# A change to a kernel

A Trainium2 kernel in Tile. Each change is traced through the code before it is run; then its result is given, and at the end why.

## The inputs

From the reference program:

~~~python
D_MODEL = 2048
BATCH = 1
SEQ = 256
DEPTH = 1
CHUNK = 64
Q_BLOCK = 128
EPS = 1e-6
DN_HEADS = 8
DN_DK = 128
DN_DV = 128
CONV_K = 4
FOX_HEADS = 8
FOX_DH = 128
DN_QK = DN_HEADS * DN_DK
DN_V = DN_HEADS * DN_DV
FOX_W = FOX_HEADS * FOX_DH
MIX_WIDTH = DN_V + FOX_W
CONV_CH = 2 * DN_QK + DN_V
IN_SIZES = (DN_QK, DN_QK, DN_V, DN_V, DN_HEADS, DN_HEADS, FOX_W, FOX_W, FOX_W, FOX_HEADS)
IN_WIDTH = 2 * DN_QK + 2 * DN_V + 2 * DN_HEADS + 3 * FOX_W + FOX_HEADS
N_GROUPS = 4
EXPERTS_PER_GROUP = 8
TOP_K = 2
D_EXPERT = 512
kernel_name = 'hybrid_deltanet_fox_hmoe_block'
_drawn_inputs = setup_inputs
def setup_inputs(seed: int = 0) -> dict:
    key = jax.random.key(seed)
    ks = jax.random.split(key, 24)
    f32 = jnp.float32
    L, D = DEPTH, D_MODEL
    nrm = lambda k_, shape, fan: jax.random.normal(k_, shape, f32) * (fan ** -0.5)
    dt = jax.random.uniform(ks[8], (L, DN_HEADS), f32, 0.001, 0.1)
    return {
        'x': jax.random.normal(ks[0], (BATCH, SEQ, D), f32),
        'c': jax.random.normal(ks[1], (BATCH, D), f32),
        'w_ada': nrm(ks[2], (L, D, 6 * D), D),
        'b_ada': 0.01 * jax.random.normal(ks[3], (L, 6 * D), f32),
        'norm1_g': 1.0 + 0.01 * jax.random.normal(ks[4], (L, D), f32),
        'w_in': nrm(ks[5], (L, D, IN_WIDTH), D),
        'conv_w': nrm(ks[6], (L, CONV_K, CONV_CH), CONV_K),
        'a_log': jnp.log(jax.random.uniform(ks[7], (L, DN_HEADS), f32, 1.0, 16.0)),
        'dt_bias': dt + jnp.log(-jnp.expm1(-dt)),
        'dn_onorm_g': 1.0 + 0.01 * jax.random.normal(ks[9], (L, DN_DV), f32),
        'fox_f_bias': jax.random.uniform(ks[10], (L, FOX_HEADS), f32, 1.0, 3.0),
        'w_out': nrm(ks[11], (L, MIX_WIDTH, D), MIX_WIDTH),
        'norm2_g': 1.0 + 0.01 * jax.random.normal(ks[12], (L, D), f32),
        'w_router_group': nrm(ks[13], (L, D, N_GROUPS), D),
        'b_router_group': 0.01 * jax.random.normal(ks[14], (L, N_GROUPS), f32),
        'w_router_expert': nrm(ks[15], (L, D, N_GROUPS * EXPERTS_PER_GROUP), D),
        'b_router_expert': 0.01 * jax.random.normal(ks[16], (L, N_GROUPS * EXPERTS_PER_GROUP), f32),
        'w1': nrm(ks[17], (L, N_GROUPS, EXPERTS_PER_GROUP, D, D_EXPERT), D),
        'w3': nrm(ks[18], (L, N_GROUPS, EXPERTS_PER_GROUP, D, D_EXPERT), D),
        'w2': nrm(ks[19], (L, N_GROUPS, EXPERTS_PER_GROUP, D_EXPERT, D), D_EXPERT),
        'final_g': 1.0 + 0.01 * jax.random.normal(ks[20], (D,), f32),
    }
def setup_inputs(seed=0):
    import zlib
    import numpy as np
    out = dict(_drawn_inputs(seed))
    spreads = {}
    factors = {'norm1_g': 3.947,
     'dn_onorm_g': 2.68,
     'norm2_g': 3.351,
     'b_router_group': 32.671,
     'b_router_expert': 3.198,
     'final_g': 32.804}
    for name, (base, spread) in spreads.items():
        noise = np.random.default_rng([zlib.crc32(name.encode()), seed]).standard_normal(out[name].shape)
        drawn = base * np.exp(spread * noise) if base else spread * noise
        out[name] = __import__('jax').numpy.asarray(drawn.astype(out[name].dtype))
    for name, factor in factors.items():
        out[name] = (out[name] * factor).astype(out[name].dtype)
    return out
~~~

## The kernel

This version passes the check below. Parts that the changes do not touch are left out, as marked.

~~~python
from contextlib import ExitStack
import concourse.bass as bass
import concourse.tile as tile
from concourse import mybir
from concourse._compat import with_exitstack
F32 = mybir.dt.float32
FR = mybir.dt.float32r
BF = mybir.dt.bfloat16
I32 = mybir.dt.int32
AF = mybir.ActivationFunctionType
OP = mybir.AluOpType
AX = mybir.AxisListType
PSUM = bass.MemoryType.PSUM
P = 128
D = 2048
T = 256
NJ = D // P
IN_W = 7192
ADA_W = 6 * D
NE = 32
DE = 512
EPS = 1e-6
BIG = 1.0e30
SLOTS = 64
RB = 6
RC = 5
WB = 5
LW1 = 2
MP = (2, 2, 1, 1, 1, 1, 0)
ARB = 3
ALAG = 1
AB = 4
R1 = 4
PRI = 400
AE = 2
AA = 1
LP = (0,)
NF = 2
AY = 4
AHEAD = 2
ADA_GAP = -8
C_STEP = 2.8
C_HEAD = 0.27
NS = 10
KQ = 4
MAN = 0
MAN1 = 1
YO = 4
YR = 3
C_INIT = 0.0
ORDER = (0, 1, 2, 3, 4, 5, 6)
JORD = (0, 1, 2, 3)
DB = 4
SY = 1
YD = 4
CB = 2
HP = 1
AC = (1024, 128)
OVP = 8
SA = 1
YF = 3
OY = 4
CAP = SLOTS
O_QA, O_KA, O_VA, O_ZA, O_AB, O_QB, O_KB, O_VB, O_F = 0, 1024, 2048, 3072, 4096, 4112, 5136, 6160, 7184
C_ID, C_STR, C_IO, C_STK, C_TRI, C_NEG, C_FOX, C_LEV = 0, 128, 256, 320, 352, 480, 608, 992
C_LATE, C_W = 320, 992 + 4 * 128
def shape_constants():
# ... lines 68 to 84 left out
    k[:, C_IO:C_IO + 64] = c
    return k
V_C, V_N1, V_CW, V_SH, V_SC, V_W = 0, 16, 32, 128, 144, 160
S_DT, S_AL, S_FB, S_RG, S_RE, S_DN, S_W = 0, 8, 16, 24, 28, 60, 188
@with_exitstack
def block_kernel(ctx: ExitStack, tc: tile.TileContext, x, w_ada, w_in, w_out, w_router, w1, w3, w2,
                 vecs, rows, small, consts, out, dbg=None):
    nc = tc.nc
    dbg = dbg or {}
    def dump(name, ap):
        if name in dbg:
            nc.gpsimd.dma_start(dbg[name], ap)
    cp = ctx.enter_context(tc.tile_pool(name="cp", bufs=1))
    V = cp.tile([P, V_W], F32, name="V")
    SM = cp.tile([P, S_W], F32, name="SM")
    KC = cp.tile([P, C_LATE], F32, name="KC")
    MOD = cp.tile([P, 3, 512], F32, name="MOD")
# ... lines 102 to 105 left out
    ones = cp.tile([P, P], F32, name="ones")
    nc.vector.memset(ones, 1.0)
    nhalf = cp.tile([P, 16], F32, name="nhalf")
    nc.gpsimd.memset(nhalf, -0.5)
    phalf = cp.tile([P, 16], F32, name="phalf")
    nc.gpsimd.memset(phalf, 0.5)
    nc.gpsimd.memset(MOD, 0.0)
    hst = ExitStack()
    hpool = hst.enter_context(tc.tile_pool(name="hpool", bufs=1, side="right"))
    wst = ExitStack()
    fst = ExitStack()
    fm = fst.enter_context(tc.tile_pool(name="fm", bufs=1))
    fr = fst.enter_context(tc.tile_pool(name="fr", bufs=1))
    fw = fst.enter_context(tc.tile_pool(name="fw", bufs=1))
    ps_acc = wst.enter_context(tc.tile_pool(name="ps_acc", bufs=4, space=PSUM))
    ps_ada = wst.enter_context(tc.tile_pool(name="ps_ada", bufs=1, space=PSUM))
    front = ExitStack()
    ps_s = front.enter_context(tc.tile_pool(name="ps_s", bufs=3, space=PSUM))
    kp = front.enter_context(tc.tile_pool(name="kp", bufs=1))
    pst1 = ExitStack()
    p1 = pst1.enter_context(tc.tile_pool(name="p1", bufs=1))
    def slot(name, dt=F32):
        return fm.tile([P, 1024], dt, name=name, tag="s4", bufs=NS)
    K = kp.tile([P, C_W - C_LATE], F32, name="K")
    def kc(c0, n):
        return K[:, c0 - C_LATE:c0 - C_LATE + n]
    triu = kc(C_TRI, P)
    xq = [[slot("xq") for u in range(2)] for t in range(2)]
# ... lines 134 to 136 left out
    nc.scalar.dma_start(K, consts[:, C_LATE:])
    nc.scalar.dma_start(SM, small.partition_broadcast(P))
    nc.gpsimd.dma_start(MOD[0:P:32], rows[:, 0:3])
    S2 = cp.tile([P, NJ], F32, name="S2")
    sc_t = cp.tile([P, NJ], F32, name="sc_t")
# ... lines 142 to 144 left out
    cbc = p1.tile([P, NJ, 32], F32, name="cbc")
    nc.vector.tensor_copy(cbc, sc_t[:, :, None].to_broadcast([P, NJ, 32]))
    def rsq(dst, ss, scale, n, e=nhalf):
        nc.gpsimd.tensor_scalar(dst, ss, scale, EPS, op0=OP.mult, op1=OP.add)
        nc.gpsimd.tensor_tensor(dst, dst, e[:, :n], op=OP.pow)
    dummy = fw.tile([P, 1024], F32, name="dummy", tag="wL", bufs=3)
    ssx = cp.tile([P, 2], F32, name="ssx")
    ssp = cp.tile([P, 2, 2], F32, name="ssp")
    for t in range(2):
        for u in range(2):
            nc.scalar.activation(dummy, xq[t][u], AF.Square, accum_out=ssp[:, t, u:u + 1])
    nc.vector.tensor_reduce(ssx, ssp, axis=AX.X, op=OP.add)
    rx = cp.tile([P, 2], F32, name="rx")
# ... lines 158 to 162 left out
    def x_transpose(j):
        pt = ps_s.tile([P, T], F32, name="pt", tag="s")
        for t in range(2):
            nc.tensor.transpose(pt[:, t * P:(t + 1) * P], xq[t][j // 8][:, j % 8 * P:(j % 8 + 1) * P], ident)
        nc.scalar.activation(xT[j // 4][:, j % 4], pt, AF.Copy)
    w_ada_r = w_ada.rearrange("(j p) c -> p j c", p=P)
    def ada_load(g, n, q):
        wt = p1.tile([P, 4, 512], F32, name="mt", tag="mt", bufs=R1)
        c0 = g * D + n * 512
        nc.sync.dma_start(wt, w_ada_r[:, 4 * q:4 * q + 4, c0:c0 + 512])
        return wt
    M1 = cp.tile([P, 2, NJ], F32, name="M1")
    hH = hpool.tile([P, NJ, T], FR, name="hH")
    hL = hpool.tile([P, NJ, T], FR, name="hL")
    def ada_dve(wt, acc, q):
        for i in range(4):
            j = 4 * q + i
            if j == 0:
                nc.vector.tensor_scalar(acc, wt[:, i], sc_t[:, j:j + 1], None, op0=OP.mult)
            else:
                nc.vector.scalar_tensor_tensor(acc, wt[:, i], sc_t[:, j:j + 1], acc, op0=OP.mult, op1=OP.add)
    def mod_T(n):
        ps = ps_ada.tile([P, 512], F32, name="ada", tag="ada")
        mrow = p1.tile([P, 512], F32, name="mrow", tag="mrow", bufs=2)
        arow = p1.tile([P, 512], F32, name="arow", tag="arow", bufs=2)
# ... lines 188 to 200 left out
    def mod_fin(n):
        src = rows_1[n]
        pt = ps_s.tile([P, 2, 4], F32, name="ptm", tag="s")
        for k, row, sel in ((1, src[0], kc(C_STK, 1)), (0, src[1], ones[:, 0:1])):
            for b in range(4):
                nc.tensor.matmul(pt[:, k, b:b + 1], row[:, b * P:(b + 1) * P], sel, start=True, stop=True)
# ... lines 207 to 211 left out
        for j in range(4 * n, 4 * n + 4):
            hf = p1.tile([P, T], F32, name="hf", tag="hf", bufs=3)
# ... lines 214 to 221 left out
    def ada_get():
        g, j, u = ada_todo.pop(0)
        wt = fp.tile([P, 1024], F32, name="at", tag="at", bufs=ARB)
        clock[1] += 1.455
        nc.sync.dma_start(wt, w_ada[j * P:(j + 1) * P, g * D + u * 1024:g * D + (u + 1) * 1024])
        ada_got.append((g, j, u, wt))
    def ada_use():
        g, j, u, wt = ada_got.pop(0)
        if j == 0 and u == 0:
            aacc[g] = fp.tile([P, 2048], F32, name="aacc", tag="aacc", bufs=1)
# ... lines 232 to 247 left out
        if j == NJ - 1 and u == 1:
            lazy.append(ada_sum(g, aacc[g]))
    def ada_some(k):
        for _ in range(k):
            if ada_todo:
                ada_get()
            if len(ada_got) > ALAG or (ada_got and not ada_todo):
                ada_use()
    def ada_sum(g, acc):
        for _ in range(AY):
            yield 1
        ps = ps_ada.tile([P, 512], F32, name="ada2", tag="ada")
        for i in range(4):
            nc.tensor.matmul(ps[32 * i:32 * i + 32], ones[:, 0:32], acc[:, i * 512:(i + 1) * 512],
                             start=True, stop=True, tile_position=(0, 32 * i))
        m = MOD[:, mod_col[g]]
        nc.vector.tensor_tensor(m, ps, m, op=OP.add)
        if g == 3:
            nc.gpsimd.dma_start(S2, m[0:P:32].rearrange("i (q j) -> i q j", j=NJ))
            nc.gpsimd.dma_start(m[0:P:32], rows[:, 3])
        done.add(("ada", g))
    w_in_r = w_in.rearrange("(j p) c -> p j c", p=P)
# ... lines 270 to 272 left out
    def pump():
        if urgent and next(urgent[0], None) is None:
            urgent.pop(0)
        while len(active) < NF:
            ready = [h for h in heads if all(k in done for k in h[0])]
            if not ready:
                break
            heads.remove(ready[0])
            active.append(ready[0][1])
        for _ in range(min(HP, len(active))):
            g = active.pop(0)
            r = next(g, None)
            if r is not None:
                active.append(g)
                clock[0] += r
        for g in list(lazy):
            if next(g, None) is None:
                lazy.remove(g)
    def drain_urgent():
        while urgent:
            pump()
    def wait_for(*keys):
        while not all(k in done for k in keys):
            yield 0
# ... lines 297 to 306 left out
    def w_load():
        src, c0, j0 = w_todo.pop(0)
        raw = fr.tile([P, 2, 512], F32, name="wr", tag="wr", bufs=WB)
        clock[1] += 1.455
        nc.sync.dma_start(raw, src[:, j0:j0 + 2, c0:c0 + 512])
        w_raw.append((j0, raw))
    def w_next():
        while len(w_ready) <= AHEAD and (w_raw or w_todo):
# ... lines 315 to 317 left out
            H = fw.tile([P, 2, 512], FR, name="wH", tag="wH", bufs=AHEAD + 1)
            L = fw.tile([P, 2, 512], FR, name="wL", tag="wL", bufs=AHEAD + 1)
# ... lines 320 to 324 left out
            w_count[0] += 1
            w_ready.append((j0, H, L))
        return w_ready.pop(0)
    def acc_pair(pool, tag):
        return [pool.tile([P, 512], F32, name="acc", tag=tag) for _ in range(2)]
    def halves(a, form):
        if form == "B":
            return a
        a = [u.rearrange("p (b t) -> p b t", b=2) for u in a]
        return [a[b // 2][:, b % 2] for b in range(4)]
    def step(acc, form, lh, ll, first, last, before=None):
        acc = halves(acc, form)
        for _ in range(2):
# ... lines 338 to 353 left out
    def ada_n():
        while ada_todo and clock[1] + 2.9 * ADA_GAP < clock[0]:
            g, j, u = ada_todo[0]
            if j == 0 and u == 0 and g != 2 and ("ada", ada_prev[g]) not in done:
                if ada_got:
                    ada_use()
                return
            ada_some(1)
    ada_prev = {4: 2, 3: 4, 5: 3}
    def ada_finish(g):
        while ("ada", g) not in done:
            if ada_todo and ada_todo[0][0] == g or ada_got and ada_got[0][0] == g:
                ada_some(1)
            pump()
    hHb = [hH[:, 4 * b:4 * b + 4] for b in range(4)]
    hLb = [hL[:, 4 * b:4 * b + 4] for b in range(4)]
    def proj(form, lh=None, ll=None, before=None):
        acc = acc_pair(ps_acc, "acc")
        for q in range(4):
            step(acc, form, lh or hHb, ll or hLb, 0, NJ - 1, before)
            ada_n()
        drain_urgent()
        return halves(acc, form)
    wab = p1.tile([P, NJ, 32], F32, name="wab")
    nc.gpsimd.memset(wab, 0.0)
    order = ExitStack()
    order.enter_context(tc.manual_schedule(engines={mybir.EngineType.PE}))
    acc_k = acc_pair(ps_acc, "acc")
    rot = [acc_pair(ps_acc, "acc"), acc_pair(ps_s, "s")]
    spill = {}
    def spilled(name, c, b, acc):
        form = "T" if c < 3 else "B"
        step(acc, form, hHb, hLb, 4 * b, 4 * b + 3)
        if b == 0:
            spill[name] = slot("spill")
        for u in range(2):
            sl = spill[name][:, u * 512:(u + 1) * 512]
            if b == 0:
                nc.scalar.activation(sl, acc[u], AF.Copy)
            else:
                nc.vector.tensor_tensor(sl, sl, acc[u], op=OP.add)
    early = ("k", "q", "v", "z0", "z1", "vb0", "vb1")
    for _ in mod_T(0):
# ... lines 397 to 401 left out
    for b in range(3):
# ... lines 403 to 414 left out
        if b == 1:
            nc.gpsimd.dma_start(wab[:, :, 0:16], w_in_r[:, :, O_AB:O_AB + 16])
            nc.gpsimd.dma_start(wab[:, :, 16:24], w_in_r[:, :, O_F:O_F + 8])
    order.close()
    b_now[0] = 3
    gp = ps_s.tile([P, T], F32, name="gp", tag="s")
# ... lines 421 to 425 left out
    gs = kp.tile([P, T], F32, name="gs")
    nc.scalar.activation(gs, gp, AF.Copy)
    pst1.close()
    fp = front.enter_context(tc.tile_pool(name="fp", bufs=1, reuse_waits="tile"))
    mixH, mixL = [None] * 4, [None] * 4
    def mix(i):
        for m in (mixH, mixL):
            if m[i // 4] is None:
                m[i // 4] = slot("mix", FR).rearrange("p (h t) -> p h t", h=4)
        return mixH[i // 4][:, i % 4], mixL[i // 4][:, i % 4]
    dnh = fp.tile([P, P], F32, name="dnh")
    beta = fp.tile([P, 2, 8], F32, name="beta")
    gl = fp.tile([P, 2, 32], F32, name="gl")
    lf = fp.tile([P, 2, 32], F32, name="lf")
    ngc = fp.tile([P, 2, 8], F32, name="ngc")
    gx = fp.tile([P, 8], F32, name="gx")
    grow = fp.tile([32, 2, T], F32, name="grow")
    s_count = [0]
    def s_tile(shape, name):
        s_count[0] += 1
        if s_count[0] % 4 == 0 and SA:
            return ps_ada.tile(shape, F32, name=name, tag="ada")
        return ps_s.tile(shape, F32, name=name, tag="s")
    def gates():
# ... lines 450 to 454 left out
        G = fp.tile([P, 2, 32], F32, name="G")
        nc.vector.tensor_copy(G, gq)
        W = fp.tile([P, 2, 16], F32, name="W")
# ... lines 458 to 462 left out
        E1 = fp.tile([P, 2, 16], F32, name="E1")
        E2 = fp.tile([P, 2, 16], F32, name="E2")
        E3 = fp.tile([P, 2, 16], F32, name="E3")
        al = fp.tile([P, 8], F32, name="al")
        eb = fp.tile([P, 2, 8], F32, name="eb")
# ... lines 468 to 485 left out
        for _ in range(8):
# ... lines 487 to 494 left out
        pr = s_tile([P, 2, T], "pr")
# ... lines 496 to 503 left out
    def head_data(name, w, bufs):
        return fp.tile([P, w, T], F32, name=name, tag=name, bufs=bufs)
    def conv_silu(ps, blk, dst):
        acc = fp.tile([P, T], F32, name="cacc", tag="cacc", bufs=CB)
        cw = V[:, V_CW:V_CW + 96]
        nc.scalar.activation(acc, ps, AF.Copy, scale=cw[:, 72 + blk:73 + blk])
        for s in range(1, 4):
            tap = (3 - s) * 24 + blk
            nc.vector.scalar_tensor_tensor(acc[:, s:], ps[:, :T - s], cw[:, tap:tap + 1], acc[:, s:],
                                           op0=OP.mult, op1=OP.add)
        th = fp.tile([P, T], F32, name="cth", tag="cth", bufs=2)
        nc.scalar.activation(th, acc, AF.Tanh, scale=0.5)
        nc.vector.scalar_tensor_tensor(dst, th, 1.0, acc, op0=OP.add, op1=OP.mult)
    live = {"kq": 0, "dec": 0, "vT": 0}
    def head_tile(got, i, name, shape, bufs):
        if i not in got:
            while live[name] >= bufs:
                yield 0
            live[name] += 1
            got[i] = fp.tile(shape, F32, name=name, tag=name, bufs=bufs)
    kqs, vts = {}, {}
    def kq_tile(i):
        return head_tile(kqs, i, "kq", [P, 2, T], KQ)
    def conv_gen(acc, blk, gr, which, key):
        for h in range(4):
            i = 4 * gr + h
            if which < 2:
                yield from kq_tile(i)
                dst = kqs[i][:, which]
            else:
                yield from head_tile(vts, i, "vT", [P, T], 4)
                dst = vts[i]
            conv_silu(acc[h], blk + h, dst)
            yield 1
        done.add(key)
    gz = {}
    def z_gen(gr):
        for t in range(2):
            g = spill[f"z{gr}"][:, t * 512:(t + 1) * 512].rearrange("p (h d) -> p h d", h=4)
            gz[gr, t] = g
            for u in range(2):
                zs = g[:, 2 * u:2 * u + 2]
                th = fp.tile([P, 2, P], F32, name="zth", tag="cth", bufs=2)
                nc.scalar.activation(th, zs, AF.Tanh, scale=0.5)
                nc.vector.scalar_tensor_tensor(th, th, 1.0, zs, op0=OP.add, op1=OP.mult)
                nc.gpsimd.tensor_tensor(zs, th, dnh[:, None, :].to_broadcast([P, 2, P]), op=OP.mult)
                yield 1
        done.add(("z", gr))
    def dn_group(gr):
        ss = fp.tile([P, 4, 2, 2], F32, name="ss", tag="ss", bufs=2)
        vs = fp.tile([P, 4, 2], F32, name="vs", tag="vs", bufs=2)
        br2 = fp.tile([P, 4, 2], F32, name="br2", tag="br2", bufs=2)
        sqs = fp.tile([P, 4, 2], F32, name="sqs", tag="sqs", bufs=2)
        sq2 = fp.tile([P, 4, 2], F32, name="sq2", tag="sq2", bufs=2)
        def norms():
            yield from wait_for("gates", ("kq", gr, 0), ("kq", gr, 1))
            for h in range(4):
# ... lines 561 to 564 left out
                sq = fp.tile([P, P], F32, name="sq", tag="sq", bufs=1)
                for w in range(2):
                    for t in range(2):
                        nc.scalar.activation(sq, pt[:, w, t], AF.Square, accum_out=ss[:, h, w, t:t + 1])
                yield 1
            nc.gpsimd.tensor_scalar(ss, ss, 1.0, 4.0 * EPS, op0=OP.mult, op1=OP.add)
            rr = fp.tile([P, 4, 2, 2], F32, name="rr", tag="rr", bufs=2)
# ... lines 572 to 581 left out
            done.add(("norm", gr))
        urgent.append(norms())
        lazy.append(dn_pre(gr, br2))
        for h in range(4):
            heads.append(([("inv", gr), ("kq", gr, 2)], dn_head(gr, gr * 4 + h, vs[:, h], sqs[:, h], sq2[:, h], h)))
    dcs, inv = {}, {}
    def dec_tile(i):
        yield from head_tile(dcs, i, "dec", [P, 6, P], DB)
    def blk(i):
        return kc(C_LEV + i * P, P)[:, None, :].to_broadcast([P, 2, P])
    def dn_pre(gr, br2s):
        yield from wait_for("gates", ("norm", gr))
        A = fp.tile([64, 16, 16], F32, name="A16", tag="A16", bufs=1)
        X = fp.tile([64, 16, 16], F32, name="X16", tag="X16", bufs=1)
        for h in range(4):
# ... lines 597 to 624 left out
            md = fp.tile([P, 2, P], F32, name="md", tag="on", bufs=2)
            nc.gpsimd.tensor_tensor(md, dec[:, 0:5:4], blk(0), op=OP.mult)
            yield 1
            mc = fp.tile([P, 2, 16], F32, name="mc16", tag="mc16", bufs=2)
# ... lines 629 to 635 left out
        for _ in range(YD):
            yield 1
        for i in range(14, -1, -1):
            n = 15 - i
            tm = fp.tile([64, 15, 15], F32, name="tm16", tag="cth", bufs=2)
# ... lines 641 to 645 left out
        sc = fp.tile([P, 4, 2, 16], F32, name="sc16", tag="sc16", bufs=1)
# ... lines 647 to 650 left out
        for _ in range(YD):
# ... lines 652 to 654 left out
    def dn_head(gr, hd, vs, sqs, sq2, hx):
        vT, AM = vts[hd], dcs[hd]
        S = fp.tile([P, 2, P], F32, name="S", tag="S", bufs=NF)
# ... lines 658 to 664 left out
        Mt = fp.tile([P, 2, P], F32, name="Mt", tag="Mt", bufs=NF)
# ... lines 666 to 670 left out
        vr = fp.tile([P, 2, P], F32, name="vr", tag="vr", bufs=NF)
        for t in range(2):
            nc.scalar.activation(vr[:, t], psv[:, t], AF.Copy, scale=vs[:, t:t + 1])
        for lv in range(1, 4):
# ... lines 675 to 679 left out
            Y = fp.tile([P, 4, P], F32, name="Y", tag="Y", bufs=NF)
# ... lines 681 to 687 left out
        w = fp.tile([P, 2, P], F32, name="w", tag="w", bufs=NF)
# ... lines 689 to 704 left out
        so = fp.tile([P, 2], F32, name="so", tag="so", bufs=3)
        sq = fp.tile([P, P], F32, name="sqo", tag="sq", bufs=1)
        for t in range(2):
            nc.scalar.activation(sq, pso[:, t], AF.Square, accum_out=so[:, t:t + 1])
        yield from wait_for(("z", gr))
        on = fp.tile([P, 2, P], F32, name="on", tag="on", bufs=2)
# ... lines 711 to 716 left out
        for _ in range(YO):
# ... lines 718 to 720 left out
        for _ in range(YO):
# ... lines 722 to 731 left out
    def fox_evac(acc, gr, which):
        for h in range(4):
            i = 8 + 4 * gr + h
            yield from kq_tile(i)
            nc.scalar.activation(kqs[i][:, which], acc[h], AF.Copy, scale=float(P) ** -0.5 if which else 1.0)
            yield 1
        done.add(("fqk", gr, which))
    def fox_head(gr, hd):
# ... lines 740 to 751 left out
        mx = fp.tile([P, 2], F32, name="mx", tag="mx", bufs=2)
        nc.vector.tensor_reduce(mx[:, 0:1], lg[:, 0:P], axis=AX.X, op=OP.max, negate=True)
        nc.vector.tensor_reduce(mx[:, 1:2], lg[:, P:], axis=AX.X, op=OP.max, negate=True)
        sm = fp.tile([P, 2], F32, name="sm", tag="sm", bufs=2)
        nc.scalar.activation(lg[:, 0:P], lg[:, 0:P], AF.Exp, bias=mx[:, 0:1], accum_out=sm[:, 0:1])
        nc.scalar.activation(lg[:, P:], lg[:, P:], AF.Exp, bias=mx[:, 1:2], accum_out=sm[:, 1:2])
        nc.vector.reciprocal(sm, sm)
        nc.vector.tensor_scalar(lg[:, 0:P], lg[:, 0:P], sm[:, 0:1], None, op0=OP.mult)
        nc.vector.tensor_scalar(lg[:, P:], lg[:, P:], sm[:, 1:2], None, op0=OP.mult)
        for _ in range(YF):
# ... lines 762 to 778 left out
    clock[:] = [0.0, C_INIT]
    lazy.append(gates())
    for c in range(7):
        if c == 0:
            step(acc_k, "T", hHb, hLb, 0, NJ - 1)
            urgent.append(conv_gen(halves(acc_k, "T"), blk0[0], 0, 0, ("kq", 0, 0)))
        else:
            spilled(early[c], c, 3, rot[c - 1] if c < 3 else acc_pair(ps_acc, "acc"))
            if c < 3:
                urgent.append(conv_gen(halves([spill[early[c]][:, u * 512:(u + 1) * 512] for u in range(2)], "T"),
                                       blk0[c], 0, c, ("kq", 0, c)))
            if c == 2:
                dn_group(0)
            if c in (3, 4):
                lazy.append(z_gen(c - 3))
        ada_n()
    for c in ORDER:
        acc = proj("T")
        if c < 3:
            urgent.append(conv_gen(acc, blk0[c] + 4, 1, c, ("kq", 1, c)))
            if c == 1:
                dn_group(1)
        else:
            gr, which = (c - 3) // 2, 1 - (c - 3) % 2
            urgent.append(fox_evac(acc, gr, which))
            if which == 0:
                for h in range(4):
                    heads.append(([("fqk", gr, 0), ("fqk", gr, 1)], fox_head(gr, gr * 4 + h)))
    dump("MOD", MOD)
    hst.close()
    xp = ctx.enter_context(tc.tile_pool(name="xp", bufs=1, side="right", reuse_waits="tile"))
    X2 = xp.tile([P, 2, D], F32, name="X2")
    for t in range(2):
        nc.scalar.dma_start(X2[:, t], x[t * P:(t + 1) * P])
    comb = xp.tile([P, 2, NE], F32, name="comb")
    posm = xp.tile([P, 2, NE], F32, name="posm")
    cof = xp.tile([P, 2, NE], F32, name="cof")
    cnt = xp.tile([P, 1], I32, name="cnt")
    def flush(j0):
        if j0 % 4 == 0:
            while not all(("hd", i) in done for i in range(j0, j0 + 4)):
                pump()
    acc = proj("B", mixH, mixL, flush)
    for g in (2, 4, 3, 5):
        ada_finish(g)
    front.close()
    hq = ctx.enter_context(tc.tile_pool(name="hq", bufs=1, side="right", reuse_waits="tile"))
    h2p = hq.tile([P, 2, NJ, P], F32, name="h2p")
    ring2 = ctx.enter_context(tc.tile_pool(name="ring2", bufs=RB, side="right", reuse_waits="tile"))
    lst = ExitStack()
    wp = lst.enter_context(tc.tile_pool(name="wp", bufs=1, side="right", reuse_waits="tile"))
    ps_w = lst.enter_context(tc.tile_pool(name="ps_w", bufs=1, space=PSUM, reuse_waits="tile"))
    RW = wp.tile([P, 512], F32, name="RW")
    nc.gpsimd.memset(RW, 0.0)
    nc.scalar.dma_start(RW[0:P:32], rows[:, 4])
    WR = wp.tile([P, NJ, 36], F32, name="WR")
    nc.scalar.dma_start(WR, w_router[:, 0])
    WP = slot("WP")[:, 0:NJ * 36].rearrange("p (j e) -> p j e", j=NJ)
    nc.scalar.dma_start(WP, w_router[:, 1])
    nc.vector.scalar_tensor_tensor(MOD[:, 1], MOD[:, 1], 1.0, RW, op0=OP.add, op1=OP.mult)
    def bcast(src, n, pool, tag, bufs):
        b = pool.tile([P, 512], F32, name="bc", tag=tag, bufs=bufs)
        nc.gpsimd.partition_broadcast(b, src[32 * n:32 * n + 1])
        return b
    sp = wp.tile([P, 2, 4], F32, name="sp")
    rs = wp.tile([P, T], F32, name="rs")
    nc.gpsimd.memset(rs, 0.0)
    stk = wp.tile([P, 36], F32, name="stk")
    nc.vector.tensor_tensor(stk, ident[:, 0:36], ident[:, 64:100], op=OP.add)
    pre = ps_w.tile([P, T], F32, name="pre", tag="pre")
    def mix_out(n, acc, g1b, G2b):
        xg = [wp.tile([P, 512], F32, name="xg", tag="xg", bufs=2) for _ in range(2)]
        for t in range(2):
            xs = X2[:, t, n * 512:(n + 1) * 512]
            tmp = wp.tile([P, 512], F32, name="tmp", tag="tmp", bufs=2)
            nc.vector.tensor_tensor(tmp, acc[t], g1b, op=OP.mult)
            nc.vector.tensor_tensor(xs, xs, tmp, op=OP.add)
            sq5 = wp.tile([P, 512], F32, name="sq5", tag="sq5", bufs=1)
            nc.scalar.activation(sq5, xs, AF.Square, accum_out=sp[:, t, n:n + 1])
            nc.gpsimd.tensor_tensor(xg[t], xs, G2b, op=OP.mult)
            nc.scalar.activation(h2p[:, t, :, 32 * n:32 * n + 32].rearrange("p j q -> p q j"),
                                 xg[t].rearrange("p (q j) -> p q j", j=NJ), AF.Copy)
        for _ in range(OY):
            yield 1
        for k2 in range(2):
            pt = ps_w.tile([P, 2, T], F32, name="ptr", tag="w", bufs=2)
            for t in range(2):
                for a in range(2):
                    k = 2 * k2 + a
                    nc.tensor.transpose(pt[:, a, t * P:(t + 1) * P], xg[t][:, k * P:(k + 1) * P], ident)
            xt = wp.tile([P, 2, T], F32, name="xt", tag="xt", bufs=2)
            nc.scalar.activation(xt, pt, AF.Copy)
            yield 1
            for a in range(2):
                m = 4 * n + 2 * k2 + a
                nc.tensor.matmul(pre[64 * a:64 * a + 36], WR[:, m], xt[:, a], start=m < 2, stop=m >= NJ - 2,
                                 tile_position=(0, 64 * a))
            yield 1
    for n in range(4):
        g1b = bcast(MOD[:, 0], n, wp, "g1b", 2)
        G2b = bcast(MOD[:, 1], n, wp, "G2b", 2)
        if n:
            acc = proj("B", mixH, mixL)
        urgent.append(mix_out(n, acc, g1b, G2b))
        if n == 1:
            pc = ps_w.tile([P, 2, 64], F32, name="pc", tag="w", bufs=2)
            for j in range(NJ):
                nc.tensor.matmul(pc[0:1, 0, 0:36], S2[:, j:j + 1], WP[:, j], start=j == 0, stop=j == NJ - 1)
            cr = wp.tile([1, 36], F32, name="cr")
            nc.scalar.activation(cr, pc[0:1, 0, 0:36], AF.Copy)
            nc.tensor.matmul(pc[:, 1, 0:36], ones[0:1], cr, start=True, stop=True)
            con = wp.tile([P, 36], F32, name="con")
            nc.vector.tensor_tensor(con, pc[:, 1, 0:36], SM[:, S_RG:S_RG + 36], op=OP.add)
    while lazy or urgent:
        pump()
    fst.close()
    est = ExitStack()
    gp2 = ctx.enter_context(tc.tile_pool(name="gp2", bufs=1, reuse_waits="tile"))
    ep = est.enter_context(tc.tile_pool(name="ep", bufs=1, reuse_waits="tile"))
    r2 = xp.tile([P, 2], F32, name="r2")
    nc.vector.tensor_reduce(r2, sp, axis=AX.X, op=OP.add)
    rsq(r2, r2, 1.0 / D, 2)
    R = wp.tile([P, 2, 36], F32, name="R")
    nc.scalar.activation(rs[0:36], pre[0:36], AF.Copy)
    nc.vector.tensor_copy(rs[64:100], pre[64:100])
    rq = ps_w.tile([P, 2, 36], F32, name="rq", tag="w", bufs=2)
# ... lines 905 to 911 left out
    def col(name, n=1, dt=F32):
        return ep.tile([P, 2, n], dt, name=name)
    def first_max(v, n, name):
        mx = col("mx" + name)
        nc.vector.tensor_reduce(mx, v, axis=AX.X, op=OP.max)
        c = col("c" + name, n)
        nc.vector.tensor_tensor(c, v, mx.to_broadcast([P, 2, n]), op=OP.is_ge)
        nc.vector.scalar_tensor_tensor(c, c, -100.0, KC[:, None, C_IO:C_IO + n].to_broadcast([P, 2, n]),
                                       op0=OP.mult, op1=OP.add)
        mi = col("mi" + name)
        nc.vector.tensor_reduce(mi, c, axis=AX.X, op=OP.min)
        nc.vector.tensor_tensor(c, c, mi.to_broadcast([P, 2, n]), op=OP.is_equal)
        return mx, c
    GLv = R[:, :, 0:4]
    mxg, ohg = first_max(GLv, 4, "g")
# ... lines 927 to 931 left out
    el4 = ep.tile([P, 2, 4, 8], F32, name="el4")
# ... lines 933 to 949 left out
    sel = ep.tile([P, 2, 4, 8], F32, name="sel")
    nc.vector.tensor_tensor(sel, ohb, sel8[:, :, None, :].to_broadcast([P, 2, 4, 8]), op=OP.mult)
    pk = ps_w.tile([P, 3, NE], F32, name="pk", tag="w", bufs=2)
# ... lines 953 to 961 left out
    nc.vector.tensor_tensor(comb.rearrange("p t (g e) -> p t g e", g=4), ohb,
                            oh1[:, :, None, :].to_broadcast([P, 2, 4, 8]), op=OP.mult)
    okm = col("okm", NE)
    nc.vector.tensor_scalar(okm, pk[:, 0:2], float(CAP), None, op0=OP.is_lt)
    nc.vector.tensor_tensor(cof, comb, okm, op=OP.mult)
# ... lines 967 to 970 left out
    mc = ep.tile([P, 1], F32, name="mc")
# ... lines 972 to 974 left out
    dump("posm", posm)
    lst.close()
    wst.close()
    zp = ctx.enter_context(tc.tile_pool(name="zp", bufs=1, side="right", reuse_waits="tile"))
    sf = zp.tile([P, 2, 4], F32, name="sf")
    FG = zp.tile([P, 512], F32, name="FG")
    nc.scalar.dma_start(FG[0:P:32], rows[:, 5])
    fgb = [bcast(FG, n, zp, "fgb", 4) for n in range(4)]
    g2b = []
    for n in range(4):
        g2b.append(bcast(MOD[:, 2], n, gp2, "g2b", 4))
    ps_h = est.enter_context(tc.tile_pool(name="ps_h", bufs=2, space=PSUM, reuse_waits="tile"))
    ps_o = est.enter_context(tc.tile_pool(name="ps_o", bufs=4, space=PSUM, reuse_waits="tile"))
    ps_g = est.enter_context(tc.tile_pool(name="ps_g", bufs=2, space=PSUM, reuse_waits="tile"))
    ring_n = [0]
    def ring2_tile():
        ring_n[0] += 1
        if ring_n[0] % (RB + RC) >= RB:
            return ep.tile([P, 2048], F32, name="r3t", tag="r3t", bufs=RC)
        return ring2.tile([P, 2048], F32, name="r2t", tag="r2t")
    w1_r = w1.rearrange("e (p j) f -> e p j f", j=NJ)
# ... lines 996 to 998 left out
    def overflow():
        most = nc.values_load(cnt[0:1, 0:1], min_val=0, max_val=T)
        with tc.If(most > CAP):
            dr = ep.tile([P, 2, P], F32, name="dr", tag="ow", bufs=2)
            for t in range(2):
                nc.vector.tensor_scalar(dr[:, t], ident, r2[:, t:t + 1], None, op0=OP.mult)
            hv = [ep.tile([P, 8, T], F32, name="hv", tag="heT", bufs=2) for _ in range(2)]
            for j in range(0, NJ, 2):
                pt = ps_g.tile([P, 2, T], F32, name="pth", tag="g")
# ... lines 1008 to 1012 left out
            with tc.For_i(0, NE, 1) as e:
                hp = [[ps_o.tile([P, 512], F32, name="hx", tag="o") for t in range(2)] for m in range(2)]
                for m, wr in enumerate((w1_r, w3_r)):
                    for q in range(4):
                        tl = ring2.tile([P, 2048], F32, name="r2t", tag="r2t").rearrange("p (j f) -> p j f", j=4)
# ... lines 1018 to 1023 left out
                hT = ep.tile([P, 4, T], F32, name="vhT", tag="ob", bufs=1)
                for t in range(2):
                    th = ep.tile([P, 512], F32, name="vth", tag="eth", bufs=2)
# ... lines 1027 to 1030 left out
                    pt = ps_g.tile([P, 4, P], F32, name="vpt", tag="g")
# ... lines 1032 to 1035 left out
                for c in range(4):
                    tl = ring2.tile([P, 2048], F32, name="r2t", tag="r2t").rearrange("p (o d) -> p o d", o=1)
                    nc.sync.dma_start(tl, w2_r[bass.ds(e, 1), :, c].rearrange("o p d -> p o d"))
                    wt.append(tl)
                for n in range(4):
                    for t in range(2):
                        py = ps_g.tile([P, 512], F32, name="vpy", tag="g")
# ... lines 1043 to 1045 left out
                        vy = ep.tile([P, 512], F32, name="vy", tag="eth", bufs=2)
                        nc.vector.tensor_tensor(vy, py, g2b[n], op=OP.mult)
                        xs = X2[:, t, n * 512:(n + 1) * 512]
                        nc.vector.tensor_tensor(xs, xs, vy, op=OP.add)
    for pr in range(NE // 2):
        e0 = 2 * pr
        if pr == OVP:
            overflow()
        oh = ep.tile([P, 2, 2, SLOTS], F32, name="oh", tag="oh", bufs=1)
        nc.vector.tensor_tensor(oh, iota[:, None, None, :].to_broadcast([P, 2, 2, SLOTS]),
                                posm[:, :, e0:e0 + 2, None].to_broadcast([P, 2, 2, SLOTS]), op=OP.is_equal)
        ohw = ep.tile([P, 2, 2, SLOTS], F32, name="ohw", tag="ohw", bufs=2)
        nc.vector.tensor_tensor(ohw, oh, comb[:, :, e0:e0 + 2, None].to_broadcast([P, 2, 2, SLOTS]), op=OP.mult)
        heT = ep.tile([P, NJ, P], F32, name="heT", tag="heT", bufs=2)
        ohr = ep.tile([P, 2, 2, SLOTS], F32, name="ohr", tag="ohr", bufs=2)
        nc.vector.tensor_tensor(ohr.rearrange("p t a s -> p t (a s)"), oh.rearrange("p t a s -> p t (a s)"),
                                r2[:, :, None].to_broadcast([P, 2, 2 * SLOTS]), op=OP.mult)
        for j4 in range(4):
            pg_ = ps_g.tile([P, 4, P], F32, name="pgt", tag="g")
            for jj in range(4):
                for t in range(2):
                    nc.tensor.matmul(pg_[:, jj], h2p[:, t, 4 * j4 + jj], ohr[:, t], start=t == 0, stop=t == 1)
            nc.vector.tensor_tensor(heT[:, 4 * j4:4 * j4 + 4], pg_,
                                    S2[:, 4 * j4:4 * j4 + 4, None].to_broadcast([P, 4, P]), op=OP.add)
        h1 = ps_h.tile([P, 512], F32, name="h1", tag="h")
        h3 = ps_h.tile([P, 512], F32, name="h3", tag="h")
        for q in range(4):
            for hx, wr in ((h1, w1_r), (h3, w3_r)):
                wt = []
                for i in range(2):
                    tl = ring2_tile().rearrange("p (j f) -> p j f", j=4)
                    nc.sync.dma_start(tl, wr[e0 + i, :, 4 * q:4 * q + 4])
                    wt.append(tl)
                for jj in range(4):
                    j = 4 * q + jj
                    for i in range(2):
                        nc.tensor.matmul(hx[64 * i:64 * i + 64], heT[:, j, 64 * i:64 * i + 64], wt[i][:, jj],
                                         start=j == 0, stop=j == NJ - 1, tile_position=(0, 64 * i))
        th = ep.tile([P, 512], F32, name="eth", tag="eth", bufs=2)
        nc.scalar.activation(th, h1, AF.Tanh, scale=0.5)
        nc.vector.scalar_tensor_tensor(th, th, 1.0, h1, op0=OP.add, op1=OP.mult)
        nc.vector.scalar_tensor_tensor(th, th, 0.5, h3, op0=OP.mult, op1=OP.mult)
        pt = ps_g.tile([P, 4, P], F32, name="pht", tag="g")
        for c in range(4):
            nc.tensor.transpose(pt[:, c], th[:, c * P:(c + 1) * P], ident)
        hT = ep.tile([P, 4, P], F32, name="hidT", tag="hidT", bufs=2)
        nc.scalar.activation(hT, pt, AF.Copy)
        pw = ps_g.tile([P, 2, P], F32, name="pwt", tag="g")
        for t in range(2):
            nc.tensor.transpose(pw[:, t], ohw[:, t].rearrange("p a b -> p (a b)"), ident)
        ow = ep.tile([P, 2, P], F32, name="ow", tag="ow", bufs=2)
        nc.scalar.activation(ow, pw, AF.Copy)
        po = [ps_o.tile([P, 512], F32, name="po", tag="o") for _ in range(4)]
        ob = ep.tile([P, D], F32, name="ob", tag="ob", bufs=1)
        def scatter(t, n):
            py = ps_g.tile([P, 512], F32, name="py", tag="g")
            nc.tensor.matmul(py, ow[:, t], ob[:, n * 512:(n + 1) * 512], start=True, stop=True)
            xs = X2[:, t, n * 512:(n + 1) * 512]
            nc.vector.tensor_tensor(xs, xs, py, op=OP.add)
            return xs
        def scale_out(n):
            nc.vector.tensor_tensor(ob[:, n * 512:(n + 1) * 512], po[n], g2b[n], op=OP.mult)
        if pr < NE // 2 - 1:
            for c in range(4):
                wt = []
                for i in range(2):
                    tl = ring2_tile()
                    nc.sync.dma_start(tl, w2_r[e0 + i, :, c])
                    wt.append(tl)
                for n in range(4):
                    for i in range(2):
                        nc.tensor.matmul(po[n][64 * i:64 * i + 64], hT[:, c, 64 * i:64 * i + 64],
                                         wt[i][:, n * 512:(n + 1) * 512], start=c == 0, stop=c == 3,
                                         tile_position=(0, 64 * i))
            for n in range(4):
                scale_out(n)
            for t in range(2):
                for n in range(4):
                    scatter(t, n)
        else:
            for n in range(4):
# ... lines 1127 to 1134 left out
                scale_out(n)
                for t in range(2):
                    xs = scatter(t, n)
                    sqf = zp.tile([P, 512], F32, name="sqf", tag="sqf", bufs=2)
                    nc.scalar.activation(sqf, xs, AF.Square, accum_out=sf[:, t, n:n + 1])
                    if n < 3:
                        nc.gpsimd.tensor_tensor(xs, xs, fgb[n], op=OP.mult)
    rf = zp.tile([P, 2], F32, name="rf")
    nc.vector.tensor_reduce(rf, sf, axis=AX.X, op=OP.add)
    rsq(rf, rf, 1.0 / D, 2)
    for t in range(2):
        for n in range(4):
            xs = X2[:, t, n * 512:(n + 1) * 512]
            if n == 3:
                nc.vector.scalar_tensor_tensor(xs, xs, rf[:, t:t + 1], fgb[n], op0=OP.mult, op1=OP.mult)
            elif n % 2:
                nc.vector.tensor_scalar(xs, xs, rf[:, t:t + 1], None, op0=OP.mult)
            else:
                nc.scalar.activation(xs, xs, AF.Copy, scale=rf[:, t:t + 1])
            if n % 2:
                nc.sync.dma_start(out[0, t * P:(t + 1) * P, (n - 1) * 512:(n + 1) * 512],
                                  X2[:, t, (n - 1) * 512:(n + 1) * 512])
    est.close()
_OUTS = [((1, 256, 2048), 'float32')]
def host_layout(inp):
# ... lines 1160 to 1164 left out
    r6 = g['b_ada'].reshape(6, 4, 512)
    rows = np.stack([r6[2], r6[4], r6[3], r6[5], g['norm2_g'].reshape(4, 512), g['final_g'].reshape(4, 512)], axis=1)
    small = np.concatenate([g[n].reshape(-1) for n in ('dt_bias', 'a_log', 'fox_f_bias', 'b_router_group',
                                                       'b_router_expert', 'dn_onorm_g')])
    wr = np.concatenate([g['w_router_group'][0], g['w_router_expert'][0]], axis=1)
    return {
        'x': g['x'][0], 'w_ada': g['w_ada'][0], 'w_in': g['w_in'][0], 'w_out': g['w_out'][0], 'w_router': np.stack([wr.reshape(NJ, P, 36).transpose(1, 0, 2), wr.reshape(P, NJ, 36)], axis=1),
        'w1': g['w1'].reshape(NE, D, DE), 'w3': g['w3'].reshape(NE, D, DE), 'w2': g['w2'].reshape(NE, DE, D),
        'vecs': vecs, 'rows': rows, 'small': small, 'consts': shape_constants(),
    }
def kernel(**inputs):
# ... lines 1176 to 1182 left out
    for name, a in host_layout(inputs).items():
        a = _np.ascontiguousarray(a)
        arrays[f"in_{name}_dram"] = a
        args.append(nc.dram_tensor(f"in_{name}_dram", a.shape, _mybir.dt.from_np(a.dtype), kind="ExternalInput").ap())
    for i, (shape, dtype) in enumerate(_OUTS):
        dt = _mybir.dt.from_np(_np.dtype(dtype))
        args.append(nc.dram_tensor(f"out_{i}_dram", shape, dt, kind="ExternalOutput").ap())
    with _tile.TileContext(nc) as tc:
        block_kernel(tc, *args)
    r = _run(nc, [arrays], core_ids=[0])
    return r.results[0]["out_0_dram"]
~~~

## The check

Each version is built for the chip and then run in the instruction-level simulator with its race detector on. The run must end, and the outputs must be finite and agree with the reference within bounds. A version can fail by a data race, a semaphore race, a deadlock, NaN or inf, wrong values, a read of memory that it has not written, or a refusal by the build. The simulator fills memory that was never written with NaN and refuses most reads of bytes that still belong to an earlier tile. Tile gives a tile its slot at its first write; tiles of one tag take their slots in the order in which the code first writes them, while other ready work may be reordered; a deadlock over slots is found when the kernel is built.

## Change 1, to the kernel above

~~~diff
--- before.py
+++ after.py
@@ -22,8 +22,9 @@
 EPS = 1e-6
 BIG = 1.0e30
 SLOTS = 64
-RB = 6
-RC = 5
+RB = 7
+RC = 7
+GA = 2
 WB = 5
 LW1 = 2
 MP = (2, 2, 1, 1, 1, 1, 0)
@@ -114,9 +115,9 @@
     hpool = hst.enter_context(tc.tile_pool(name="hpool", bufs=1, side="right"))
     wst = ExitStack()
     fst = ExitStack()
-    fm = fst.enter_context(tc.tile_pool(name="fm", bufs=1))
     fr = fst.enter_context(tc.tile_pool(name="fr", bufs=1))
     fw = fst.enter_context(tc.tile_pool(name="fw", bufs=1))
+    fm = fst.enter_context(tc.tile_pool(name="fm", bufs=1))
     ps_acc = wst.enter_context(tc.tile_pool(name="ps_acc", bufs=4, space=PSUM))
     ps_ada = wst.enter_context(tc.tile_pool(name="ps_ada", bufs=1, space=PSUM))
     front = ExitStack()
@@ -828,18 +829,19 @@
     lst = ExitStack()
     wp = lst.enter_context(tc.tile_pool(name="wp", bufs=1, side="right", reuse_waits="tile"))
     ps_w = lst.enter_context(tc.tile_pool(name="ps_w", bufs=1, space=PSUM, reuse_waits="tile"))
-    RW = wp.tile([P, 512], F32, name="RW")
+    wqs = ExitStack()
+    wq = wqs.enter_context(tc.tile_pool(name="wq", bufs=1, reuse_waits="tile"))
+    RW = wq.tile([P, 512], F32, name="RW", tag="tmp", bufs=2)
     nc.gpsimd.memset(RW, 0.0)
     nc.scalar.dma_start(RW[0:P:32], rows[:, 4])
-    WR = wp.tile([P, NJ, 36], F32, name="WR")
+    WR = wq.tile([P, NJ, 36], F32, name="WR")
     nc.scalar.dma_start(WR, w_router[:, 0])
     WP = slot("WP")[:, 0:NJ * 36].rearrange("p (j e) -> p j e", j=NJ)
     nc.scalar.dma_start(WP, w_router[:, 1])
     nc.vector.scalar_tensor_tensor(MOD[:, 1], MOD[:, 1], 1.0, RW, op0=OP.add, op1=OP.mult)
-    def bcast(src, n, pool, tag, bufs):
-        b = pool.tile([P, 512], F32, name="bc", tag=tag, bufs=bufs)
-        nc.gpsimd.partition_broadcast(b, src[32 * n:32 * n + 1])
-        return b
+    def bcast(dst, src, n):
+        nc.gpsimd.partition_broadcast(dst, src[32 * n:32 * n + 1])
+        return dst
     sp = wp.tile([P, 2, 4], F32, name="sp")
     rs = wp.tile([P, T], F32, name="rs")
     nc.gpsimd.memset(rs, 0.0)
@@ -847,14 +849,13 @@
     nc.vector.tensor_tensor(stk, ident[:, 0:36], ident[:, 64:100], op=OP.add)
     pre = ps_w.tile([P, T], F32, name="pre", tag="pre")
     def mix_out(n, acc, g1b, G2b):
-        xg = [wp.tile([P, 512], F32, name="xg", tag="xg", bufs=2) for _ in range(2)]
+        xg = [wq.tile([P, 512], F32, name="xg", tag="xg", bufs=2) for _ in range(2)]
         for t in range(2):
             xs = X2[:, t, n * 512:(n + 1) * 512]
-            tmp = wp.tile([P, 512], F32, name="tmp", tag="tmp", bufs=2)
+            tmp = wq.tile([P, 512], F32, name="tmp", tag="tmp", bufs=2)
             nc.vector.tensor_tensor(tmp, acc[t], g1b, op=OP.mult)
             nc.vector.tensor_tensor(xs, xs, tmp, op=OP.add)
-            sq5 = wp.tile([P, 512], F32, name="sq5", tag="sq5", bufs=1)
-            nc.scalar.activation(sq5, xs, AF.Square, accum_out=sp[:, t, n:n + 1])
+            nc.scalar.activation(tmp, xs, AF.Square, accum_out=sp[:, t, n:n + 1])
             nc.gpsimd.tensor_tensor(xg[t], xs, G2b, op=OP.mult)
             nc.scalar.activation(h2p[:, t, :, 32 * n:32 * n + 32].rearrange("p j q -> p q j"),
                                  xg[t].rearrange("p (q j) -> p q j", j=NJ), AF.Copy)
@@ -866,7 +867,7 @@
                 for a in range(2):
                     k = 2 * k2 + a
                     nc.tensor.transpose(pt[:, a, t * P:(t + 1) * P], xg[t][:, k * P:(k + 1) * P], ident)
-            xt = wp.tile([P, 2, T], F32, name="xt", tag="xt", bufs=2)
+            xt = wq.tile([P, 2, T], F32, name="xt", tag="xt", bufs=2)
             nc.scalar.activation(xt, pt, AF.Copy)
             yield 1
             for a in range(2):
@@ -875,8 +876,8 @@
                                  tile_position=(0, 64 * a))
             yield 1
     for n in range(4):
-        g1b = bcast(MOD[:, 0], n, wp, "g1b", 2)
-        G2b = bcast(MOD[:, 1], n, wp, "G2b", 2)
+        g1b = bcast(wq.tile([P, 512], F32, name="g1b", tag="g1b", bufs=2), MOD[:, 0], n)
+        G2b = bcast(wq.tile([P, 512], F32, name="G2b", tag="G2b", bufs=2), MOD[:, 1], n)
         if n:
             acc = proj("B", mixH, mixL)
         urgent.append(mix_out(n, acc, g1b, G2b))
@@ -889,11 +890,12 @@
             nc.tensor.matmul(pc[:, 1, 0:36], ones[0:1], cr, start=True, stop=True)
             con = wp.tile([P, 36], F32, name="con")
             nc.vector.tensor_tensor(con, pc[:, 1, 0:36], SM[:, S_RG:S_RG + 36], op=OP.add)
+    nc.scalar.dma_start(MOD[0:P:32, 1], rows[:, 5])
     while lazy or urgent:
         pump()
+    wqs.close()
     fst.close()
     est = ExitStack()
-    gp2 = ctx.enter_context(tc.tile_pool(name="gp2", bufs=1, reuse_waits="tile"))
     ep = est.enter_context(tc.tile_pool(name="ep", bufs=1, reuse_waits="tile"))
     r2 = xp.tile([P, 2], F32, name="r2")
     nc.vector.tensor_reduce(r2, sp, axis=AX.X, op=OP.add)
@@ -975,21 +977,20 @@
     dump("posm", posm)
     lst.close()
     wst.close()
-    zp = ctx.enter_context(tc.tile_pool(name="zp", bufs=1, side="right", reuse_waits="tile"))
-    sf = zp.tile([P, 2, 4], F32, name="sf")
-    FG = zp.tile([P, 512], F32, name="FG")
-    nc.scalar.dma_start(FG[0:P:32], rows[:, 5])
-    fgb = [bcast(FG, n, zp, "fgb", 4) for n in range(4)]
-    g2b = []
-    for n in range(4):
-        g2b.append(bcast(MOD[:, 2], n, gp2, "g2b", 4))
+    sf = xp.tile([P, 2, 4], F32, name="sf")
     ps_h = est.enter_context(tc.tile_pool(name="ps_h", bufs=2, space=PSUM, reuse_waits="tile"))
     ps_o = est.enter_context(tc.tile_pool(name="ps_o", bufs=4, space=PSUM, reuse_waits="tile"))
     ps_g = est.enter_context(tc.tile_pool(name="ps_g", bufs=2, space=PSUM, reuse_waits="tile"))
     ring_n = [0]
     def ring2_tile():
+        n = ring_n[0]
         ring_n[0] += 1
-        if ring_n[0] % (RB + RC) >= RB:
+        if RB + RC <= n < RB + RC + 3:
+            tag, bufs = (("heT", 2), ("ob", 1), ("g2b", 1))[n - RB - RC]
+            return ep.tile([P, 2048], F32, name="r4t", tag=tag, bufs=bufs)
+        if n >= RB + RC:
+            n -= 3
+        if n % (RB + RC) >= RB:
             return ep.tile([P, 2048], F32, name="r3t", tag="r3t", bufs=RC)
         return ring2.tile([P, 2048], F32, name="r2t", tag="r2t")
     w1_r = w1.rearrange("e (p j) f -> e p j f", j=NJ)
@@ -1060,7 +1061,7 @@
         ohr = ep.tile([P, 2, 2, SLOTS], F32, name="ohr", tag="ohr", bufs=2)
         nc.vector.tensor_tensor(ohr.rearrange("p t a s -> p t (a s)"), oh.rearrange("p t a s -> p t (a s)"),
                                 r2[:, :, None].to_broadcast([P, 2, 2 * SLOTS]), op=OP.mult)
-        for j4 in range(4):
+        def gather(j4):
             pg_ = ps_g.tile([P, 4, P], F32, name="pgt", tag="g")
             for jj in range(4):
                 for t in range(2):
@@ -1069,7 +1070,11 @@
                                     S2[:, 4 * j4:4 * j4 + 4, None].to_broadcast([P, 4, P]), op=OP.add)
         h1 = ps_h.tile([P, 512], F32, name="h1", tag="h")
         h3 = ps_h.tile([P, 512], F32, name="h3", tag="h")
+        for j4 in range(GA):
+            gather(j4)
         for q in range(4):
+            if q + GA < 4:
+                gather(q + GA)
             for hx, wr in ((h1, w1_r), (h3, w3_r)):
                 wt = []
                 for i in range(2):
@@ -1081,6 +1086,9 @@
                     for i in range(2):
                         nc.tensor.matmul(hx[64 * i:64 * i + 64], heT[:, j, 64 * i:64 * i + 64], wt[i][:, jj],
                                          start=j == 0, stop=j == NJ - 1, tile_position=(0, 64 * i))
+        if pr == NE // 2 - 1:
+            fgt = ep.tile([P, 2048], F32, name="fgb", tag="heT", bufs=2)
+            fgb = [bcast(fgt[:, n * 512:(n + 1) * 512], MOD[:, 1], n) for n in range(4)]
         th = ep.tile([P, 512], F32, name="eth", tag="eth", bufs=2)
         nc.scalar.activation(th, h1, AF.Tanh, scale=0.5)
         nc.vector.scalar_tensor_tensor(th, th, 1.0, h1, op0=OP.add, op1=OP.mult)
@@ -1117,6 +1125,9 @@
                         nc.tensor.matmul(po[n][64 * i:64 * i + 64], hT[:, c, 64 * i:64 * i + 64],
                                          wt[i][:, n * 512:(n + 1) * 512], start=c == 0, stop=c == 3,
                                          tile_position=(0, 64 * i))
+            if pr == 0:
+                g2t = ep.tile([P, 2048], F32, name="g2b", tag="g2b", bufs=1)
+                g2b = [bcast(g2t[:, n * 512:(n + 1) * 512], MOD[:, 2], n) for n in range(4)]
             for n in range(4):
                 scale_out(n)
             for t in range(2):
@@ -1135,11 +1146,11 @@
                 scale_out(n)
                 for t in range(2):
                     xs = scatter(t, n)
-                    sqf = zp.tile([P, 512], F32, name="sqf", tag="sqf", bufs=2)
+                    sqf = ep.tile([P, 512], F32, name="sqf", tag="eth", bufs=2)
                     nc.scalar.activation(sqf, xs, AF.Square, accum_out=sf[:, t, n:n + 1])
                     if n < 3:
                         nc.gpsimd.tensor_tensor(xs, xs, fgb[n], op=OP.mult)
-    rf = zp.tile([P, 2], F32, name="rf")
+    rf = xp.tile([P, 2], F32, name="rf")
     nc.vector.tensor_reduce(rf, sf, axis=AX.X, op=OP.add)
     rsq(rf, rf, 1.0 / D, 2)
     for t in range(2):
~~~

### Trace

**Step 1. The hunks.**
- Constants: `RB` 6→7, `RC` 5→7, and a new `GA = 2`.
- Pool order: `fm` is now opened after `fr` and `fw`.
- New left pool `wq`: it takes `RW` (tag `tmp`, bufs 2), `WR`, `xg`, `tmp`, `xt`, `g1b` and `G2b` out of `wp`. `bcast` now takes a destination.
- `mix_out`: `sq5` is gone, and the Square writes `tmp`.
- A scalar DMA of `rows[:, 5]` goes into `MOD[0:P:32, 1]`, then `wqs.close()`. `gp2` and `zp` are removed; `sf` and `rf` go to `xp`.
- `ring2_tile`: tiles 14, 15 and 16 come from tags `heT`, `ob` and a new `g2b` of `ep`.
- `gather(j4)` is interleaved with the w1/w3 loop.
- `fgt` (tag `heT`), `g2t` (tag `g2b`) and `sqf` (tag `eth`) are new `ep` tiles.

**Step 2. Pool nesting.** On the left, `front.close()` has run before `wq` opens, so the stack is `cp, fr, fw, fm, wq`. `wqs.close()` precedes `fst.close()`, which is last in, first out. On the right the order is `xp, hq, ring2, wp`, and `lst.close()` pops `wp`. Does anything use `wq` after its close? Its users are `RW`, `WR`, `bcast` in the `n` loop, and `mix_out`; `while lazy or urgent: pump()` exhausts the generators before `wqs.close()`. `con`, `cr`, `R`, `rs` and `sp` stay in `wp`.

**Step 3. Space, first phase (bytes per partition, while `wq` is open).** `cp`: V 640, SM 752, KC 1280, MOD 6144, ones 512 and small tiles of about 400 give about 9.7 K. `fm` is 10·4096 = 40960, `fr` 5·4096 = 20480, `fw` 2·3·4096 = 24576. `wq`: five double-buffered 2048-byte tags (`tmp`, `xg`, `xt`, `g1b`, `G2b`) give 20480, plus WR 2304 = 22784. Right: `xp` about 17200, `hq` 16384, `ring2` 7·8192 = 57344, and `wp` about 2000 (rs 1024, stk, cr, con, R and others). The sum is about 211.5 K against about 208 KiB. That leaves about 1.5 K, and lines 102–105 and 905–911 are left out, so the total cannot be closed exactly.

**Step 4. Space, expert phase.** `ep`: r3t 57344, heT 16384, ob 8192, g2b 8192, eth 4096, oh 1024, ohw 2048, ohr 2048, hidT 4096, ow 2048 = 105472, plus about 1500 of `col` tiles and the like. With `cp` 9744, `xp` 17204, `hq` 16384, `ring2` 57344 and `wp` 2000 still alive at the router, the sum is about 209.6 K. That again fits with about 3.2 K to spare. Both totals sit just under the usable size the Trainium skill gives for SBUF (about 208 KiB). Padding of small tiles could take part of the margin; the printed lines show no overflow.

**Step 5. `RW` sharing tag `tmp`.** `RW` is first written by the memset, then by the DMA, and read once by the `MOD[:, 1]` instruction. The first `tmp` is written later, in `mix_out(0)`. With two slots, the third tile of the tag takes `RW`'s slot after that read. The memset covers the partitions that the DMA leaves, as before.

**Step 6. The Square into `tmp`.** VectorE runs `xs = xs + tmp`; ScalarE then reads `xs` and overwrites `tmp`. This is a write after a read on another engine, but the ACTIVATE also reads the `xs` that this add wrote, so it must wait for the add. The wait that orders the data orders the overwrite too.

**Step 7. `MOD[:, 1]` reused for final_g.** Does an old reader remain? All four `G2b` broadcasts precede the DMA in code, and `ada_finish` has run for 2, 4, 3 and 5. The router modification reads `MOD[:, 1]` earlier still. Shapes: `rows` is stacked as 4×6×512, so `rows[:, 5]` is [4, 512], and `MOD[0:P:32, 1]` is [4, 512]. Rows 0, 32, 64 and 96 are exactly what `src[32 * n:32 * n + 1]` reads. The tracked write-after-read orders the DMA behind the fourth broadcast. That broadcast needs the `G2b` slot of n=1, whose `mix_out` is drained inside the `proj` of n=2, so no cycle forms. `MOD[:, 2]` is untouched and holds the g=5 result.

**Step 8. Ring trips.** One pair draws 16 w1/w3 tiles and 8 w2 tiles in the printed path. n=0..6 go to `r2t`, 7..13 to `r3t`. n=14 and 15 (q=3, h3, i=0 and 1) go to `heT` and `ob`; n=16 (w2, c=0, i=0) goes to `g2b`. n=17 becomes 14, 14 % 14 = 0, so `r2t`. Middle trip: n=24 becomes 21, 21 % 14 = 7, so `r3t`. The old count incremented before its modulo; the new one uses the value before it, and no reader depends on the phase. All shapes are [P, 2048], equal to `heT`'s 16·128, `ob`'s D and `g2t`.

**Step 9. Could the borrowed slots deadlock?** `heT`, in first-write order: heT(0), r4t, heT(1), and so on. heT(0) is written by `gather(0)`, ahead of tile 14. heT(1) needs heT(0) or tile 14 released; both are last read by the q=3 matmuls of pair 0, which need tiles 14 and 15, whose slots were free (`heT`'s second, and `ob`'s only one). `ob` is written in `scale_out`, after the h3 matmuls read tile 15. `g2t` is written after the c loop, and tile 16's readers are the c=0 matmuls. Nothing awaited by tiles 14–16 waits on their successors.

**Step 10. `g2b` before its first read.** It is assigned at `pr == 0` before `scale_out(n)`; 0 takes the `pr < NE // 2 - 1` branch. `overflow()` runs at pr 8 and reads the closure variable, bound by then. No other tile of tag `g2b` follows, so the data stay to the end. Overflow's own ring draws go straight to `ring2`, 12 per loop trip over 7 slots; its left-out lines are not guessed at.

**Step 11. `fgt`.** At pr 15 it is allocated after the last heT; the slot it takes held pair 14's heT, read long before. It is written by GpSimd from SBUF to SBUF, legal because no PSUM is involved. Its readers are the `n < 3` multiplies and `fgb[3]` at the end, before `est.close()`.

**Step 12. `gather`.** GA=2: 0 and 1 are gathered first; q=0 gathers 2, q=1 gathers 3, and q=2 and 3 gather none. Matmul q reads heT blocks 4q..4q+3, gathered already. The open groups in `h1`/`h3` sit in `ps_h` banks and the gathers write `ps_g` banks, so a start flag's clearing, which the Trainium skill puts at one bank × the quadrants written, cannot reach the open groups. Within a bank each pg_ group ends before the next starts.

**Step 13. `sqf`, `sf`, `rf`.** `sqf` has shape [P, 512], as `eth` does; `th`'s readers (the transposes) precede it. All eight columns of `sf` are written by `accum_out` before the reduce. `xp` already takes `r2` after later pools have opened, and it stays open to the end.

**Step 14. Weighing.** No certain fault was found. The tightest point is the space during `wq`, fitting by an estimated 1.5 K with some tiles unseen. The riskiest new access is tile 16 in slot `g2b`, closed by `g2t` being written only after the c loop. The forecast is a pass, with refusal for space as the main alternative.

Verdict before the run: it passes the check (chance of passing: 80 in 100).

### Result

The version passed the check.

## Why change 1 passed

A near version deadlocked:

~~~text
DeadlockException: Deadlock detected!
Tile r4t_6788 (needed by I-6789, InstDMACopy from kernel.py::1124) is waiting for a slot of tag 'g2b' of pool 'ep' (bufs=1); all of that tag's slots are held by g2b_6762.
Tile oh_7590 (needed by I-7591, InstTensorTensor from kernel.py::1056) is waiting for a slot of tag 'oh' (without tag= or offset=, a tile's tag is its name) of pool 'ep' (bufs=1); all of that tag's slots are held by oh_7348.
Tile ohw_7350 (needed by I-7351, InstTensorTensor from kernel.py::1059) is waiting for a slot of tag 'ohw' (without tag= or offset=, a tile's tag is its name) of pool 'ep' (bufs=2); all of that tag's slots are held by ohw_6866, ohw_7108.
[cut]
~~~

From that version to this one:

~~~diff
--- before.py
+++ after.py
@@ -1087,7 +1087,4 @@
                         nc.tensor.matmul(hx[64 * i:64 * i + 64], heT[:, j, 64 * i:64 * i + 64], wt[i][:, jj],
                                          start=j == 0, stop=j == NJ - 1, tile_position=(0, 64 * i))
-        if pr == 0:
-            g2t = ep.tile([P, 2048], F32, name="g2b", tag="g2b", bufs=1)
-            g2b = [bcast(g2t[:, n * 512:(n + 1) * 512], MOD[:, 2], n) for n in range(4)]
         if pr == NE // 2 - 1:
             fgt = ep.tile([P, 2048], F32, name="fgb", tag="heT", bufs=2)
@@ -1129,4 +1126,7 @@
                                          wt[i][:, n * 512:(n + 1) * 512], start=c == 0, stop=c == 3,
                                          tile_position=(0, 64 * i))
+            if pr == 0:
+                g2t = ep.tile([P, 2048], F32, name="g2b", tag="g2b", bufs=1)
+                g2b = [bcast(g2t[:, n * 512:(n + 1) * 512], MOD[:, 2], n) for n in range(4)]
             for n in range(4):
                 scale_out(n)
~~~

The place most easily broken is tag `g2b` of `ep`, which has `bufs=1` but serves two tiles. `ring2_tile` hands draw 16 to that tag. Pair 0 draws 0 to 15 for w1/w3 (4·2·2), so draw 16 is its first w2 tile, at `c == 0`, `i == 0`. The other tile is `g2t`. `scale_out` reads it in every pair, so it never gives its slot back before pair 15.

In the passing version `g2t` is created after the `c` loop. The weight tile is written first, its readers are the `c == 0` matmuls, and the slot then frees for the broadcasts.

The near version wrote `g2t` before `th`, ahead of the `c` loop. The message shows the result: `r4t_6788`, needed by an `InstDMACopy`, waits for `g2b`, "held by g2b_6762". The holder's release needs `scale_out`, which reads `po`, which needs the matmuls on `r4t_6788`: a closed cycle. The waits on `oh_7590` and `ohw_7350` are likely later pairs stalled behind it.

The deciding rule comes from the code and the message: with one slot, a long-lived tile must be first written after every short-lived tile of its tag that its own last reader depends on. Tile found this while building, before any run in the simulator.

On a chip. No chip run of this version is shown, and a pass in the simulator leaves that open.

The trace in hindsight. The forecast was right. Step 9 decided it: "`g2t` is written after the c loop, and tile 16's readers are the c=0 matmuls", and step 14 named that slot as the riskiest. The near version confirms it. Recounted: draws 14 and 15 fall at q=3 for `h3`, draw 16 at c=0, draw 17 maps to 14 and so to `r2t`; `ep`'s listed tags total 105472 bytes; `wq` totals 22784.

Steps 3 and 4 rested on left-out lines for their space totals (about 1.5 K and 3.2 K spare), and the build's success settles that the pools fit. Step 10 left `overflow`'s unseen lines unguessed.

To carry over. When a ring borrows a one-slot tag that a long-lived tile will later own, count the draws to find the borrowing trip, and check that the long-lived tile is first written after the borrowed tile's last reader.
